# A change to a kernel

A Trainium2 kernel in raw Bass. Each change is traced through the code before it is run; then its result is given, and at the end why.

## The inputs

From the reference program:

~~~python
D_MODEL = 1024
BATCH = 1
SEQ = 512
DEPTH = 2
HEAD_DIM = 64
N_HEADS = D_MODEL // HEAD_DIM
N_KV_HEADS = 4
GRID_W = 64
NA_ROWS_MAX = 8
NA_COLS = 16
WINDOW = 128
BLOCK = 128
N_BUCKETS = 32
MAX_EXACT = 8
MAX_DISTANCE = 128
D_FF = 4 * D_MODEL
N_MIXERS = 2
N_A_LAYERS = (DEPTH + 1) // 2
N_B_LAYERS = DEPTH // 2
EPS = 1e-6
kernel_name = "hybrid_natten_swa_sqrelu_encoder"
_drawn_inputs = setup_inputs
def setup_inputs(seed: int = 0) -> dict:
    key = jax.random.key(seed)
    ks = jax.random.split(key, 14)
    f32 = jnp.float32
    D = D_MODEL
    kvd = N_KV_HEADS * HEAD_DIM
    res_scale = (2 * DEPTH) ** -0.5
    return {
        "x": jax.random.normal(ks[0], (BATCH, SEQ, D), f32),
        "mix_norm": 1.0 + 0.01 * jax.random.normal(ks[1], (DEPTH, D), f32),
        "mlp_norm": 1.0 + 0.01 * jax.random.normal(ks[2], (DEPTH, D), f32),
        "final_norm": 1.0 + 0.01 * jax.random.normal(ks[3], (D,), f32),
        "na_w_qkv": jax.random.normal(ks[4], (N_A_LAYERS, D, 3 * D), f32) * D ** -0.5,
        "na_rpb": 0.1 * jax.random.normal(ks[5], (N_A_LAYERS, N_HEADS, 2 * NA_ROWS_MAX - 1, 2 * NA_COLS - 1), f32),
        "na_w_o": jax.random.normal(ks[6], (N_A_LAYERS, D, D), f32) * D ** -0.5 * res_scale,
        "swa_w_qkv": jax.random.normal(ks[7], (N_B_LAYERS, D, D + 2 * kvd), f32) * D ** -0.5,
        "swa_sinks": 0.5 * jax.random.normal(ks[8], (N_B_LAYERS, N_HEADS), f32),
        "swa_w_o": jax.random.normal(ks[9], (N_B_LAYERS, D, D), f32) * D ** -0.5 * res_scale,
        "t5_rel_table": 0.1 * jax.random.normal(ks[10], (N_BUCKETS, N_HEADS), f32),
        "mlp_w_in": jax.random.normal(ks[11], (DEPTH, D, D_FF), f32) * D ** -0.5,
        "mlp_w_out": jax.random.normal(ks[12], (DEPTH, D_FF, D), f32) * D_FF ** -0.5 * res_scale,
    }
def setup_inputs(seed=0):
    import zlib
    import numpy as np
    out = dict(_drawn_inputs(seed))
    spreads = {}
    factors = {'mix_norm': 8.0,
     'mlp_norm': 6.749,
     'final_norm': 36.432,
     'na_rpb': 7.66,
     'swa_sinks': 8.0,
     't5_rel_table': 33.43}
    for name, (base, spread) in spreads.items():
        noise = np.random.default_rng([zlib.crc32(name.encode()), seed]).standard_normal(out[name].shape)
        drawn = base * np.exp(spread * noise) if base else spread * noise
        out[name] = __import__('jax').numpy.asarray(drawn.astype(out[name].dtype))
    for name, factor in factors.items():
        out[name] = (out[name] * factor).astype(out[name].dtype)
    return out
~~~

## The kernel

This version passes the check below. Parts that the changes do not touch are left out, as marked.

~~~python
import numpy as np
from contextlib import ExitStack
import concourse.bass as bass
from concourse import mybir
F32 = mybir.dt.float32
F32R = mybir.dt.float32r
ALU = mybir.AluOpType
ACT = mybir.ActivationFunctionType
P = 128
D, SEQ, FF = 1024, 512, 4096
HD, HEADS, KV = 64, 16, 4
ROWS, COLS = 8, 64
NA_COLS = 16
KT = D // P
PAIRS = HEADS // 2
QT = SEQ // P
# ... lines 17 to 21 left out
QC = COLS // QT
# ... lines 23 to 30 left out
RELS = 2 * P + 1
T5_W = P - QC + BAND
UNIT = 6 * P
CH_NA, CH_NAO, CH_MLP0 = 0, 24, 32
CH_SW, CH_SWO, CH_MLP1 = 96, 108, 116
CHUNKS = 180
GR_NA, GR_NAO, GR_MLP0, GR_SW, GR_SWO, GR_MLP1 = 0, 24, 32, 80, 92, 100
# ... lines 38 to 43 left out
NA_EARLY = [(0, 8), (8, 14), (14, 20)]
SPLIT_AFTER = {0: 5, 2: 6, 5: 7, 6: 8, 7: 9}
UNITS_NA = 2 * PAIRS
TI_NA, TI_MLP0, TI_SW, TI_MLP1 = 0, 16, 48, 58
NORMS = 5
class At:
    def __init__(self, a, b=0, i=None):
        self.a, self.b, self.i = a, b, i
    def __add__(self, n):
        return At(self.a + n, self.b, self.i)
    def __mul__(self, n):
        return At(self.a * n, self.b * n, self.i)
    @property
    def v(self):
        return self.a if self.i is None or self.b == 0 else self.i * self.b + self.a
    @property
    def half(self):
        return At(self.a // 2, self.b // 2, self.i)
    @property
    def odd(self):
        return self.a % 2
def encoder(nc, xT, wstream, gains, rpb, sinks, rel_table, na_mask, onehot, out):
    t5_dram = nc.dram_tensor("t5_shifted", (QC, HEADS, T5_W), F32, kind="Internal").ap()
    rpb_dram = nc.dram_tensor("rpb_shifted", (QC, HEADS, RPB_R, BIASC), F32, kind="Internal").ap()
    with ExitStack() as ctx:
        def sb(name, shape, dt=F32):
            return ctx.enter_context(nc.sbuf_tensor(name, shape, dt))
        def sem(name):
            return ctx.enter_context(nc.semaphore(name))
        x = sb("x_res", [P, KT, SEQ])
        h_hi, h_lo = sb("h_hi", [P, KT, SEQ], F32R), sb("h_lo", [P, KT, SEQ], F32R)
        w_raw = sb("w_raw", [P, 2, CHUNK])
        w_hi, w_lo = sb("w_hi", [P, 2, CHUNK], F32R), sb("w_lo", [P, 2, CHUNK], F32R)
# ... lines 77 to 85 stand in the diff
        bias_m = sb("bias_masked", [P, 2, QT, WC, ROWS])
        rpb_pad = sb("rpb_pad", [HEADS, RPB_R, PITCH])
        onehot_sb = sb("onehot_sb", [32, RELS])
        sqsum = sb("sqsum", [P, SEQ])
        rstd = sb("rstd", [P, SEQ])
# ... lines 91 to 95 left out
        sink, nsink = sb("sink", [P, HEADS]), sb("nsink", [P, HEADS])
        table = sb("table", [32, HEADS])
        nmax, rsum = sb("nmax", [P, 2, QT]), sb("rsum", [P, 2, QT])
        esink, rden = sb("esink", [P, 2, QT]), sb("rden", [P, 2, 2, 2, 1])
        t5_row = vT[0:HEADS, :]
        sw_sink, sw_nsink = sb("sw_sink", [P, 2, 2]), sb("sw_nsink", [P, 2, 2])
# ... lines 102 to 109 stand in the diff
        rpb_landed, rpb_stored, t5_stored = sem("rpb_landed"), sem("rpb_stored"), sem("t5_stored")
        na_bias_landed = [sem("na_bias_landed0"), sem("na_bias_landed1")]
        t5_bias_landed = [sem("t5_bias_landed0"), sem("t5_bias_landed1")]
        y_stored, sinks_placed, rpb_stored_odd = sem("y_stored"), sem("sinks_placed"), sem("rpb_stored_odd")
        filled, pool_filled, ident_made = sem("filled"), sem("pool_filled"), sem("ident_made")
        t5_product, t5_cleared, t5_made = sem("t5_product"), sem("t5_cleared"), sem("t5_made")
        nsink_made = sem("nsink_made")
        w_hi_made, w_split, w_used = sem("w_hi_made"), sem("w_split"), sem("w_used")
        acc_taken = sem("acc_taken")
        early_done = sem("early_done")
        squared, tile_hi, tile_split = sem("squared"), sem("tile_hi"), sem("tile_split")
        x_prepared, h_split, sq_cleared = sem("x_prepared"), sem("h_split"), sem("sq_cleared")
        stat_done, std_made, rstd_made = sem("stat_done"), sem("std_made"), sem("rstd_made")
        bias_made, logits_begun = sem("bias_made"), sem("logits_begun")
        scores_done, logits_made, probs_made = sem("scores_done"), sem("logits_made"), sem("probs_made")
# ... lines 125 to 131 stand in the diff
        half_tokens = [slice(0, SEQ // 2), slice(SEQ // 2, SEQ)]
        last_stats = [misc_ps[:].rearrange("p a b -> p (a b)")[:, 0:SEQ // 2],
                      pt_ps[:, 0:2, :].rearrange("p a b -> p (a b)")]
        LAST_G = GR_MLP1 + 24 + HALF + KT - 1
        def f32(ap):
            return ap.bitcast(F32)
# ... lines 138 to 141 left out
        def in_tiles(t):
            return t.rearrange("p (j r c) -> p j r c", j=QT, c=QC)
        def by_tile(t):
            return t.rearrange("p (r j c) -> p j r c", j=QT, c=QC)
        def window(j):
            return slice(WIN0[j] * ROWS, (WIN0[j] + WC) * ROWS)
# ... lines 148 to 153 stand in the diff
            at = (n % 2) * UNIT + blocks * P * hh
            return probs[:, at:at + blocks * P]
        def half_tiles(t, g):
            return by_tile(t)[:, 2 * g:2 * g + 2, :, :]
        def half_blocks(t, hh):
            return t[:, 256 * hh:256 * (hh + 1)]
        def sw_unit_by(p, n, by):
            return p + (n + by) // 4, (n + by) % 4
        def sw_bank(g):
            return misc_ps if g else o_ps
# ... lines 164 to 167 left out
        def _(sp):
            def load_weights(c):
                if c.a >= 2 or c.b:
                    sp.wait_ge(w_split, (c + -1).v)
                sp.dma_start(w_raw[:, c.odd, :], wstream[c.v]).then_inc(w_landed[c.odd], 16)
# ... lines 173 to 183 left out
            for c in range(0, QC, 2):
                sp.dma_start(rpb_dram[c], rpb_pad[:, :, QC - 1 - c:QC - 1 - c + BIASC]).then_inc(rpb_stored, 16)
# ... lines 186 to 195 left out
        def _(pool):
            nc.gpsimd.memset(rpb_pad[:], 0.0).then_inc(pool_filled, 1)
            nc.gpsimd.memset(ident[:], 0.0).then_inc(pool_filled, 1)
            pool.wait_ge(pool_filled, 2)
# ... lines 200 to 208 stand in the diff
            def load_na_bias(pair):
                heads = bass.ds((pair * 2).v, 2)
                if pair.a >= 2 or pair.b:
                    pool.wait_ge(bias_made, (pair * 2 + -2).v)
                for r in range(ROWS):
                    pool.dma_start(bias[QC * r:QC * (r + 1), pair.odd, :, :],
                                   rpb_dram[:, heads, ROWS - 1 - r:RPB_R - r, :].rearrange("c h r u -> c h (r u)")
                                   ).then_inc(na_bias_landed[pair.odd], 16)
            def masked_bias(pair, g):
                if g == 0:
                    pool.wait_ge(na_bias_landed[pair.odd], ((pair.half + 1) * (16 * ROWS)).v)
                if pair.a >= 1 or pair.b:
                    pool.wait_ge(logits_made, (pair * 2 + (g - 1)).v)
                for i in range(4):
                    rows, j = bias[:, pair.odd, i // 2, :].rearrange("p (r u) -> p r u", u=BIASC), 2 * g + i % 2
                    ins = nc.gpsimd.tensor_tensor(bias_m[:, g, i, :, :].rearrange("p c r -> p r c"),
                                                  rows[:, :, U0[j]:U0[j] + WC],
                                                  mask[:, j:j + 1, :].to_broadcast([P, ROWS, WC]), ALU.add)
                ins.then_inc(bias_made, 1)
            def load_t5_bias(pair):
                heads = bass.ds((pair * 2).v, 2)
                for a in range(P // QC):
                    at = P - QC - QC * a
                    pool.dma_start(bias[QC * a:QC * (a + 1), pair.odd, :, :], t5_dram[:, heads, at:at + BAND]
                                   ).then_inc(t5_bias_landed[pair.odd], 16)
            def place_sinks(pair):
                heads = bass.ds((pair * 2).v, 2)
                nc.gpsimd.tensor_copy(sw_sink[:, pair.odd, :], sink[:, heads])
                nc.gpsimd.tensor_copy(sw_nsink[:, pair.odd, :], nsink[:, heads]).then_inc(sinks_placed, 1)
# ... lines 238 to 246 stand in the diff
                    pair = At(n, 2, i)
                    load_na_bias(pair + 1)
                    masked_bias(pair, 0)
                    masked_bias(pair, 1)
# ... lines 251 to 253 left out
            for q in range(QC):
                pool.dma_start(t5_dram[q], t5_row[:, QC - 1 - q:QC - 1 - q + T5_W]).then_inc(t5_stored, 16)
            pool.wait_ge(bias_made, HEADS)
            pool.wait_ge(t5_stored, 16 * QC)
# ... lines 258 to 261 left out
            with pool.Fori(1, PAIRS // 2) as i:
                for n in range(2):
                    pair = At(n, 2, i)
                    pool.wait_ge(probs_made, (pair * 4 + (UNITS_NA - 4)).v)
# ... lines 266 to 269 left out
        def _(pe):
# ... lines 271 to 278 left out
            def part(c, g, tile, ks, k0=0, first=True, last=True, taken=False):
# ... lines 280 to 283 left out
                for k in ks:
                    b = slice(k * P, (k + 1) * P)
                    ins = product(acc[g.odd][:], (w_hi[:, c.odd, b], w_lo[:, c.odd, b]), tile(k0 + k),
# ... lines 287 to 290 left out
            def early_part(ch, gr, heads_before, start, stop):
                heads = 0
                for n in range(start, stop):
# ... lines 294 to 303 left out
                    bank = acc[g][:] if g < 2 else s_ps[:, g - 2, :]
                    odd = (ch + c) % 2
                    ins = product(bank, (w_hi[:, odd, b], w_lo[:, odd, b]), u_tile(k), k == 0, k == KT - 1)
# ... lines 307 to 319 left out
            def transpose_v(blocks):
                for n, src in enumerate(blocks):
                    ins = nc.tensor.transpose(misc_ps[:, n, :], src, ident[:])
                ins.then_inc(vt_done, 1)
            def head_products(dst, queries, keys):
                parts = (((u_hi, k_hi), True, False), ((u_hi, k_lo), False, False), ((u_lo, k_hi), False, True))
                for (a, b), start, stop in parts:
                    for hh in range(2):
                        s = slice(HD * hh, HD * (hh + 1))
                        ins = nc.tensor.matmul(dst(hh), a[s, queries[0], queries[1]], b[s, keys[0], keys[1]],
                                               start=start, stop=stop)
                return ins
            def na_scores(p, g):
                unit = p * 2 + g
                if unit.a >= 1:
                    pe.wait_ge(logits_made, unit.v)
                for jj in range(2):
                    j = 2 * g + jj
                    ins = head_products(lambda hh: s_ps[:, hh, 256 * jj:256 * (jj + 1)],
                                        (8 + p.odd, slice(P * j, P * (j + 1))), (p.odd, window(j)))
                ins.then_inc(scores_done, 1)
            def na_transpose(p, g):
                unit = p * 2 + g
                pe.wait_ge(probs_made, (unit + 1).v)
                if unit.a >= 1:
                    pe.wait_ge(pt_split, unit.v)
                for j in range(QT):
                    for b in range(2):
                        ins = nc.tensor.transpose(pt_ps[:, 2 * j + b, :], na_probs[:, j, b * P:(b + 1) * P],
                                                  ident[:])
                ins.then_inc(pt_done, 1)
            def values(dst, tiles, v_blocks, hh):
# ... lines 352 to 358 stand in the diff
                                           start=b == 0, stop=b == last)
                    if not b:
                        low()
                return ins
            def transpose_o(done, bank):
                pe.wait_ge(o_summed, (done + 1).v)
# ... lines 365 to 385 stand in the diff
            def na_step(m, dense=True, attend=True, before=True):
                p, c, g = m + -1, m * 3 + CH_NA, m * 3 + GR_NA
                def dense_part(n, half=None):
                    if dense and m.a == 0 and n == 0:
                        part_after_norm(c, g, 0)
                    elif dense:
                        part(c + n, g + n, h_tile, ALL if half is None else ALL[4 * half:4 * half + 4])
                    else:
                        start, stop = NA_EARLY[n]
                        middle = (start + stop) // 2
                        early_part(CH_NAO, GR_NAO, 0, middle if half == 1 else start, middle if half == 0 else stop)
# ... lines 397 to 406 stand in the diff
                if attend:
                    na_transpose(p, 0)
                    na_v_blocks(p, 1)
                    na_scores(p, 1)
                dense_part(1)
# ... lines 412 to 426 stand in the diff
                    part(At(ch + EARLY + n), At(gr + EARLY + n), u_tile, ALL, taken=True)
                for n in range(2, 4):
                    part(At(ch + EARLY + n), At(gr + EARLY + n), u_tile, ALL)
            def last_group(split):
                pe.wait_ge(tile_split, split + HALF)
                for n, t in enumerate(half_tokens):
                    pe.wait_ge(acc_taken, LAST_G + n - 1)
                    bank = acc[1 - n][:, t]
                    for c in range(2):
                        if n == 0:
                            pe.wait_ge(w_split, CHUNKS - 1 + c)
                        for k in range(BLOCKS):
# ... lines 439 to 441 left out
                            ins = product(bank, (w_hi[:, c, b], w_lo[:, c, b]), (u_hi[:, kk, t], u_lo[:, kk, t]),
# ... lines 443 to 447 left out
                    ins.then_inc(w_used, 1)
# ... lines 449 to 488 left out
            def sw_transpose(p, n):
                unit = sw_unit(p, n)
# ... lines 491 to 493 left out
                for hh in range(2):
                    for b in range(SW_BLOCKS[n][1]):
                        ins = nc.tensor.transpose(pt_ps[:, at, :], sw_probs(n, hh)[:, b * P:(b + 1) * P], ident[:])
                        at += 1
                ins.then_inc(pt_done, 1)
            def sw_values(p, n):
# ... lines 500 to 503 left out
                for hh in range(2):
                    ins = values(sw_bank(n // 2)[:, 2 * hh + n % 2, :], range(nb * hh, nb * hh + nb),
# ... lines 506 to 512 left out
            def sw_step(m, before=True, last=None):
                p, c, g = m + -1, m + (CH_SW + 4), m + (GR_SW + 4)
                def dense_part(n):
                    if last == 8:
                        early_part(CH_SWO, GR_SWO, HEADS, n + 4, n + 5)
                    elif n < 4:
                        part(c, g, h_tile, [4 + n])
                    elif last == 7:
                        early_part(CH_SWO, GR_SWO, HEADS, n - 4, n - 3)
                    else:
                        part(c + 1, g + 1, h_tile, [n - 4])
# ... lines 524 to 538 left out
            na_step(At(0), attend=False)
            na_step(At(1), before=False)
            with pe.Fori(0, 3) as i:
                for n in range(2):
# ... lines 543 to 551 stand in the diff
            part(At(CH_SW + 2), At(GR_SW + 2), h_tile, ALL)
            sw_v_blocks(0)
            part(At(CH_SW + 3), At(GR_SW + 3), h_tile, ALL)
            part(At(CH_SW + 4), At(GR_SW + 4), h_tile, ALL)
            sw_v_blocks(1)
            part(At(CH_SW + 5), At(GR_SW + 5), h_tile, range(4))
            pe.wait_ge(v_split, UNITS_NA + 2)
# ... lines 559 to 572 left out
        def _(act):
            def split_weights(c):
                if c.a >= 2:
                    act.wait_ge(w_used, (c + -1).v)
                act.wait_ge(w_landed[c.odd], ((c.half + 1) * 16).v)
                nc.scalar.copy(w_hi[:, c.odd, :], w_raw[:, c.odd, :]).then_inc(w_hi_made, 1)
# ... lines 579 to 591 left out
            def load_sqrt():
                nc.scalar.activation(one[:, 0:1], ones[:, 0:1], ACT.Sqrt)
            def deviation(n):
                act.wait_ge(stat_done, n + 1)
                nc.scalar.activation(rstd[:], flat(misc_ps[:]), ACT.Sqrt, bias=eps[:], scale=1.0 / D
                                     ).then_inc(std_made, 1)
            def tile_high(g, e, dst, square=None, order=None):
                act.wait_ge(acc_taken, (g + 1).v)
                src = scaled[:, e.odd, :]
                if square is not None:
                    nc.scalar.activation(src, src, ACT.Square).then_inc(squared, 1)
                    act.wait_ge(squared, (square + 1).v)
                if order is not None:
                    dst, src = order[0](dst), order[1](src)
                nc.scalar.copy(dst, src).then_inc(tile_hi, 1)
            def v_high(batch, dst):
                act.wait_ge(vt_done, (batch + 1).v)
                nc.scalar.copy(dst, misc_ps[:].rearrange("p n (h d) -> p n h d", h=2)).then_inc(v_hi_made, 1)
            def exponent(src, slot, i):
                return nc.scalar.activation(src, src, ACT.Exp, bias=nmax[:, slot, i:i + 1], scale=-1.0,
                                            accum_out=rsum[:, slot, i:i + 1])
# ... lines 613 to 657 stand in the diff
            def output_projection(ch, gr, norm):
                split_weights(At(ch + EARLY))
                for k in range(KT):
                    prepare_x(norm, At(k), lambda: act.wait_ge(acc_taken, gr + k + 1))
                    if k in SPLIT_AFTER:
                        split_weights(At(ch + SPLIT_AFTER[k]))
                load_sqrt()
# ... lines 665 to 709 left out
            def sw_exp(p, n, hh):
# ... lines 711 to 713 left out
                else:
                    act.wait_ge(logits_made, (sw_unit(p, n) + 1).v)
                ins = exponent(sw_probs(n, hh), g, 2 * hh + n % 2)
                if hh == 1:
                    ins.then_inc(probs_made, 1)
            def sw_sinks(p, g):
                if g == 0:
                    act.wait_ge(sinks_placed, (p + 1).v)
                for hh in range(2):
                    s = slice(2 * hh, 2 * hh + 2)
                    ins = nc.scalar.activation(esink[:, g, s], nmax[:, g, s], ACT.Exp, bias=sw_sink[:, p.odd, hh:hh + 1])
                ins.then_inc(esink_made, 1)
# ... lines 726 to 732 stand in the diff
                    sw_exp(p, n, 0)
                    if n == 0 and before:
                        sw_o_high(p + -1, 0)
                    if n == 2 and before:
# ... lines 737 to 750 left out
            for k in range(KT):
                prepare_x(0, At(k), lambda: act.wait_ge(x_landed[k], 16))
                if k == 5:
                    split_weights(At(1))
            na_step(At(0), attend=False)
            na_step(At(1), before=False)
            with act.Fori(0, 3) as i:
# ... lines 758 to 763 stand in the diff
            deviation(2)
            split_weights(At(CH_SW + 2))
            tile_high(At(GR_SW), At(TI_SW), k_hi[:, 0, :])
            split_weights(At(CH_SW + 3))
# ... lines 768 to 786 left out
        def _(dve):
            def split_weights(c):
                dve.wait_ge(w_hi_made, (c + 1).v)
                nc.vector.tensor_tensor(w_lo[:, c.odd, :], w_raw[:, c.odd, :], f32(w_hi[:, c.odd, :]),
                                        ALU.subtract).then_inc(w_split, 1)
# ... lines 792 to 809 left out
            def scale(c, g, dst, factor, op=ALU.mult, order=lambda t: t):
# ... lines 811 to 817 left out
            def tile_low(e, dst, hi, order=(lambda t: t, lambda t: t)):
                dve.wait_ge(tile_hi, (e + 1).v)
                nc.vector.tensor_tensor(order[0](dst), order[1](scaled[:, e.odd, :]), order[0](f32(hi)),
                                        ALU.subtract).then_inc(tile_split, 1)
            def v_low(batch, s):
                dve.wait_ge(v_hi_made, (batch + 1).v)
                nc.vector.tensor_tensor(v_lo[:, s, :, :], misc_ps[:].rearrange("p n (h d) -> p n h d", h=2),
                                        f32(v_hi[:, s, :, :]), ALU.subtract).then_inc(v_split, 1)
            def pt_low(unit, blocks):
                dve.wait_ge(pt_hi_made, (unit + 1).v)
                nc.vector.tensor_tensor(pt_lo[:, 0:blocks, :], pt_ps[:, 0:blocks, :], f32(pt_hi[:, 0:blocks, :]),
                                        ALU.subtract).then_inc(pt_split, 1)
            def o_sum(done, unit, g, bank, dens):
                dve.wait_ge(pv_done, (unit + 1).v)
                parts = bank[:].rearrange("p i (t d) -> p i d t", t=2)
                dens(g)
                nc.vector.tensor_reduce(o_raw[:].rearrange("p h j d -> p (h j) d"), parts, mybir.AxisListType.X, ALU.add).then_inc(o_added, 1)
# ... lines 835 to 859 stand in the diff
            def na_logits(p, g):
                unit = p * 2 + g
                dve.wait_ge(scores_done, (unit + 1).v)
                dve.wait_ge(bias_made, (unit + 1).v)
                if unit.a >= 1:
                    dve.wait_ge(pt_done, unit.v)
                dve.sem_inc(logits_begun, 1)
# ... lines 867 to 894 stand in the diff
                    tile_low(e, k_lo[:, m.odd, :], k_hi[:, m.odd, :], (by_column, tokens))
                if attend:
                    if not dense:
                        split_weights(At(CH_NAO + 2))
# ... lines 899 to 904 left out
            def add_to_x(c, g, k):
                dve.wait_ge(w_used, (c + 1).v)
                nc.vector.tensor_tensor(x[:, k.v, :], acc[g.odd][:], x[:, k.v, :], ALU.add).then_inc(acc_taken, 1)
            def add_early(ch, done_before, k):
# ... lines 909 to 912 left out
                bank = acc[k][:] if k < 2 else s_ps[:, k - 2, :]
                nc.vector.tensor_tensor(x[:, k, :], bank, x[:, k, :], ALU.add).then_inc(acc_taken, 1)
            def output_projection(ch, gr, norm):
                def add(k):
                    if k < EARLY:
                        add_early(ch, 0 if norm == 1 else EARLY - 1, k)
                    else:
                        add_to_x(At(ch + k), At(gr + k), At(k))
                split_weights(At(ch + EARLY))
                add(0)
                for k in range(KT):
                    if k < EARLY - 1:
                        add(k + 1)
                    elif k >= EARLY:
                        add(k)
                    finish_x(norm, At(k))
                    if k in SPLIT_AFTER:
                        split_weights(At(ch + SPLIT_AFTER[k]))
            def last_norm():
                def add(n):
# ... lines 933 to 936 left out
                def reciprocal(n):
                    t = half_tokens[n]
                    dve.wait_ge(std_made, NORMS + n)
                    nc.vector.reciprocal(rstd[:, t], rstd[:, t]).then_inc(rstd_made, 1)
                    dve.wait_ge(rstd_made, NORMS + n)
# ... lines 942 to 988 left out
            def sw_logits(p, n):
                unit = sw_unit(p, n)
                dve.wait_ge(scores_done, (unit + 1).v)
                if n == 0:
                    dve.wait_ge(t5_bias_landed[p.odd], ((p.half + 1) * (16 * P // QC)).v)
                    dve.wait_ge(sinks_placed, (p + 1).v)
                dve.wait_ge(pt_done, (unit + -1).v)
# ... lines 996 to 998 left out
                for hh in range(2):
                    ins = logits(sw_probs(n, hh), s_ps[:, hh, 0:nb * P], bias[:, p.odd, hh, at:at + nb * P], sw_nsink[:, p.odd, hh:hh + 1],
                                 n // 2, 2 * hh + n % 2)
                    if hh == 0:
                        ins.then_inc(first_logits, 1)
                ins.then_inc(logits_made, 1)
            def sw_o_sum(p, g):
                done = p * 2 + (HEADS + g)
                def dens(g):
                    dve.wait_ge(esink_made, (p * 2 + (g + 1)).v)
                    nc.vector.tensor_tensor(dens_of(rden, g), rsum[:, g, :], esink[:, g, :], ALU.add).then_inc(den_made, 1)
                    made = p * 4 + (HEADS + 2 * g)
                    dve.wait_ge(den_made, (made + 1).v)
                    nc.vector.reciprocal(dens_of(rden, g), dens_of(rden, g)).then_inc(den_made, 1)
                    dve.wait_ge(den_made, (made + 2).v)
                o_sum(done, sw_unit(p, 2 * g + 1), g, sw_bank(g), dens)
# ... lines 1015 to 1021 stand in the diff
                tile_low(m + (TI_SW + 2), u_lo[:, 8 + m.odd, :], u_hi[:, 8 + m.odd, :])
            def sw_step(m, before=True, dense=True):
                p = m + -1
                for n in range(4):
                    sw_logits(p, n)
                    if n == 0 and before:
                        sw_o_low(p + -1, 0)
                    if n == 1 and before:
                        sw_o_sum(p + -1, 1)
                    if n == 2 and before:
# ... lines 1032 to 1041 stand in the diff
                        split_weights(m + (CH_SW + 5))
                    if n == 3 and not dense:
                        split_weights(m + (CH_SW + 6))
            nc.vector.memset(ones[:], 1.0).then_inc(filled, 1)
# ... lines 1046 to 1054 left out
            dve.wait_ge(consts_landed, 16 * 2)
            nc.vector.tensor_scalar(nsink[:], sink[:], -1.0, None, ALU.mult).then_inc(nsink_made, 1)
# ... lines 1057 to 1065 left out
            nc.vector.tensor_copy(t5_row[:, P - 1:P - 1 + RELS], flat(misc_ps[:])[0:HEADS, 0:RELS]).then_inc(t5_made, 1)
# ... lines 1067 to 1171 left out
~~~

## The check

Each version is built for the chip and then run in the instruction-level simulator with its race detector on. The run must end, and the outputs must be finite and agree with the reference within bounds. A version can fail by a data race, a semaphore race, a deadlock, NaN or inf, wrong values, a read of memory that it has not written, or a refusal by the build. The simulator fills memory that was never written with NaN and refuses most reads of bytes that still belong to an earlier tile.

## Change 1, to the kernel above

~~~diff
--- before.py
+++ after.py
@@ -77,9 +77,11 @@
         u_hi, u_lo = sb("u_hi", [P, HALF, SEQ], F32R), sb("u_lo", [P, HALF, SEQ], F32R)
         k_hi, k_lo = sb("k_hi", [P, 2, SEQ], F32R), sb("k_lo", [P, 2, SEQ], F32R)
         v_parts = sb("v_parts", [P, 8, 2, 2, HD], F32R)
-        v_hi, v_lo = v_parts[:, :, :, 0, :], v_parts[:, :, :, 1, :]
+        v_quarters = v_parts[:].rearrange("p n h t d -> p n (h t) d")
+        v_hi, v_lo = v_quarters[:, :, 0:4:3, :], v_quarters[:, :, 1:3, :]
         o_raw, o_tok = sb("o_raw", [P, 2, 2, HD]), sb("o_tok", [P, 2, 2, HD])
-        pt_hi, pt_lo = sb("pt_hi", [P, 8, P], F32R), sb("pt_lo", [P, 8, P], F32R)
+        pt_parts = sb("pt_parts", [P, 2, 8, P], F32R)
+        pt_hi, pt_lo = pt_parts[:, 0, :, :], pt_parts[:, 1, :, :]
         bias = sb("bias_pairs", [P, 2, 2, BAND])
         probs = sb("probs", [P, 2 * UNIT])
         vT = sb("vT", [P, SEQ])
@@ -102,8 +104,8 @@
         acc = [ctx.enter_context(nc.psum_tensor(f"acc{n}", [P, SEQ], F32)) for n in range(2)]
         s_ps = ctx.enter_context(nc.psum_tensor("s_ps", [P, 2, 512], F32))
         pt_ps = ctx.enter_context(nc.psum_tensor("pt_ps", [P, 8, P], F32))
-        o_ps = ctx.enter_context(nc.psum_tensor("o_ps", [P, QT, P], F32))
-        misc_ps = ctx.enter_context(nc.psum_tensor("misc_ps", [P, QT, P], F32))
+        om_ps = ctx.enter_context(nc.psum_tensor("om_ps", [P, 2, QT, P], F32))
+        o_ps, misc_ps = om_ps[:, 0, :, :], om_ps[:, 1, :, :]
         w_landed = [sem("w_landed0"), sem("w_landed1")]
         x_landed = [sem(f"x_landed{k}") for k in range(KT)]
         gain_landed, consts_landed, table_landed = sem("gain_landed"), sem("consts_landed"), sem("table_landed")
@@ -125,7 +127,8 @@
         pt_done, pt_hi_made, pt_split, pv_done = sem("pt_done"), sem("pt_hi_made"), sem("pt_split"), sem("pv_done")
         o_added, o_summed, ot_done, esink_made = sem("o_added"), sem("o_summed"), sem("ot_done"), sem("esink_made")
         vt_done, v_hi_made, v_split = sem("vt_done"), sem("v_hi_made"), sem("v_split")
-        den_made = sem("den_made")
+        den_made, exp_made, na_first_logits = sem("den_made"), sem("exp_made"), sem("na_first_logits")
+        o_shifted = sem("o_shifted")
         first_logits = sem("first_logits")
         o_hi_made, o_split = sem("o_hi_made"), sem("o_split")
         y_made = sem("y_made")
@@ -148,6 +151,9 @@
         def flat(t):
             return t.rearrange("p a b -> p (a b)")
         last_square = probs[:, SEQ:2 * SEQ]
+        o_far = o_raw[:].rearrange("p h j d -> p (h j d)").rearrange("p (j n) -> p j n", j=2)
+        o_t = o_tok[:].rearrange("p h j d -> p (h j d)").rearrange("p (j n) -> p j n", j=2)
+        TOP, BOTTOM = slice(0, HD), slice(HD, P)
         na_probs = probs[:, 0:QT * ROWS * WC].rearrange("p (j n) -> p j n", j=QT)
         def sw_probs(n, hh):
             blocks = SW_BLOCKS[n][1]
@@ -200,9 +206,6 @@
             nc.gpsimd.affine_select(out=ident[:], in_=ident[:], compare_op=ALU.not_equal, fill=1.0, base=0,
                                     pattern=[[-1, P]], channel_multiplier=1).then_inc(ident_made, 1)
             pool.dma_start(mask[:], na_mask).then_inc(consts_landed, 16)
-            pool.dma_start(sink[:], sinks.partition_broadcast(P)).then_inc(consts_landed, 16)
-            pool.dma_start(table[:], rel_table).then_inc(table_landed, 16)
-            pool.dma_start(onehot_sb[:], onehot).then_inc(table_landed, 16)
             pool.wait_ge(rpb_landed, 16)
             for c in range(1, QC, 2):
                 pool.dma_start(rpb_dram[c], rpb_pad[:, :, QC - 1 - c:QC - 1 - c + BIASC]).then_inc(rpb_stored_odd, 16)
@@ -238,9 +241,12 @@
             pool.wait_ge(rpb_stored, 16 * QC // 2)
             pool.wait_ge(rpb_stored_odd, 16 * QC // 2)
             load_na_bias(At(0))
+            load_na_bias(At(1))
+            pool.dma_start(sink[:], sinks.partition_broadcast(P)).then_inc(consts_landed, 16)
+            pool.dma_start(table[:], rel_table).then_inc(table_landed, 16)
+            pool.dma_start(onehot_sb[:], onehot).then_inc(table_landed, 16)
             pool.wait_ge(consts_landed, 16 * 2)
             masked_bias(At(0), 0)
-            load_na_bias(At(1))
             masked_bias(At(0), 1)
             with pool.Fori(0, PAIRS // 2 - 1) as i:
                 for n in range(1, 3):
@@ -352,7 +358,8 @@
                 last = len(tiles) - 1
                 for b, (t, n) in enumerate(zip(tiles, v_blocks)):
                     def low():
-                        nc.tensor.matmul(dst[:, 0:HD], pt_lo[:, t, :], v_hi[:, n, hh, :], start=False, stop=False)
+                        nc.tensor.matmul(dst[:, HD * hh:HD * (hh + 1)], pt_lo[:, t, :], v_hi[:, n, hh, :], start=False,
+                                         stop=False)
                     if b:
                         low()
                     ins = nc.tensor.matmul(dst, pt_hi[:, t, :], v_parts[:, n, hh, :, :].rearrange("p a b -> p (a b)"),
@@ -365,21 +372,27 @@
                 for jj in range(2):
                     ins = nc.tensor.transpose(bank[:, jj, :], o_tok[:, jj, :, :].rearrange("p a b -> p (a b)"), ident[:])
                 ins.then_inc(ot_done, 1)
+            def outputs_read(units):
+                pe.wait_ge(o_summed, units.v)
             def na_values(p, g):
                 unit = p * 2 + g
                 pe.wait_ge(pt_split, (unit + 1).v)
-                pe.wait_ge(v_split, (unit + 1).v)
+                pe.wait_ge(v_split, (p * 2 + 2).v)
                 if unit.a >= 1:
-                    pe.wait_ge(o_split, unit.v)
-                for i in range(4):
-                    hh, j = i // 2, 2 * g + i % 2
-                    ins = values(o_ps[:, i, :], [2 * i, 2 * i + 1], [2 * j, 2 * j + 1], hh)
+                    outputs_read(unit)
+                for jj in range(2):
+                    for hh in range(2):
+                        for b in range(2):
+                            ins = nc.tensor.matmul(om_ps[:, jj, 2 * hh:2 * hh + 2, :],
+                                                   v_parts[:, 2 * (2 * g + jj) + b, hh, :, :].rearrange("p a b -> p (a b)"),
+                                                   pt_parts[:, :, 2 * (2 * hh + jj) + b, :], start=b == 0, stop=b == 1)
                 ins.then_inc(pv_done, 1)
             def na_v_blocks(p, batch):
                 if batch == 0:
                     pe.wait_ge(acc_taken, (p * 3 + (GR_NA + 3)).v)
                     if p.a >= 1:
                         pe.wait_ge(v_split, (p * 2).v)
+                        outputs_read(p * 2)
                 else:
                     pe.wait_ge(v_split, (p * 2 + 1).v)
                 transpose_v([vT[:, window(2 * batch + j)][:, P * b:P * (b + 1)] for j in range(2) for b in range(2)])
@@ -397,10 +410,8 @@
                 if attend:
                     pe.wait_ge(tile_split, (p * 2 + (TI_NA + 2)).v)
                     na_scores(p, 0)
+                    dense_part(0, 0)
                     na_v_blocks(p, 0)
-                if attend and before:
-                    dense_part(0, 0)
-                    transpose_o(p * 2 + -1, o_ps)
                     dense_part(0, 1)
                 else:
                     dense_part(0)
@@ -412,15 +423,13 @@
                 if attend:
                     na_values(p, 0)
                     na_transpose(p, 1)
-                    dense_part(2, 0)
-                    transpose_o(p * 2, o_ps)
-                    dense_part(2, 1)
+                dense_part(2)
+                if attend:
                     na_values(p, 1)
-                else:
-                    dense_part(2)
             def output_projection(ch, gr, heads_before, start, bank):
                 early_part(ch, gr, heads_before, start, LAST_OUT)
-                transpose_o(At(heads_before + HEADS - 1), bank)
+                if bank is not None:
+                    transpose_o(At(heads_before + HEADS - 1), bank)
                 early_part(ch, gr, heads_before, LAST_OUT, len(EARLY_BLOCKS))
                 for n in range(2):
                     pe.wait_ge(acc_taken, gr + n + 1)
@@ -543,9 +552,10 @@
                     na_step(At(2 + n, 2, i))
             na_step(At(8), dense=False)
             pe.wait_ge(table_landed, 16 * 2)
+            outputs_read(At(UNITS_NA))
             nc.tensor.matmul(flat(misc_ps[:])[0:HEADS, 0:RELS], table[:], onehot_sb[:], start=True,
                              stop=True).then_inc(t5_product, 1)
-            output_projection(CH_NAO, GR_NAO, 0, NA_EARLY[-1][1], o_ps)
+            output_projection(CH_NAO, GR_NAO, 0, NA_EARLY[-1][1], None)
             mlp(CH_MLP0, GR_MLP0, TI_MLP0, 1)
             part_after_norm(At(CH_SW), At(GR_SW), 2)
             part(At(CH_SW + 1), At(GR_SW + 1), h_tile, ALL)
@@ -613,45 +623,62 @@
             def pt_high(unit, blocks):
                 act.wait_ge(pt_done, (unit + 1).v)
                 nc.scalar.copy(pt_hi[:, 0:blocks, :], pt_ps[:, 0:blocks, :]).then_inc(pt_hi_made, 1)
-            def o_high(done, tile, g, grid, bank):
-                act.wait_ge(ot_done, (done + 1).v)
-                dst, src = u_hi[:, tile.v, :], bank[:, 0:2, :]
-                if grid:
-                    dst, src = half_tiles(dst, g), src.rearrange("p j (r c) -> p j r c", c=QC)
-                else:
-                    dst, src = half_blocks(dst, g), flat(src)
-                nc.scalar.copy(dst, src).then_inc(o_hi_made, 1)
+            def na_o_shift(p, g):
+                unit = p * 2 + g
+                act.wait_ge(pv_done, (unit + 1).v)
+                if unit.a >= 1:
+                    act.wait_ge(o_summed, unit.v)
+                nc.scalar.copy(o_far[TOP, :, :], om_ps[BOTTOM, :, 0, :])
+                nc.scalar.copy(o_far[BOTTOM, :, :], om_ps[TOP, :, 2, :]).then_inc(o_shifted, 1)
             def na_o_high(p, g):
-                o_high(p * 2 + g, p, g, True, o_ps)
+                unit = p * 2 + g
+                act.wait_ge(o_summed, (unit + 1).v)
+                nc.scalar.copy(half_tiles(u_hi[:, p.v, :], g),
+                               o_t.rearrange("p j (r c) -> p j r c", c=QC)).then_inc(o_hi_made, 1)
             def na_exp(p, g):
                 unit = p * 2 + g
-                act.wait_ge(logits_made, (unit + 1).v)
+                act.wait_ge(na_first_logits, (unit + 1).v)
                 for i in range(4):
+                    if i == 2:
+                        act.wait_ge(logits_made, (unit + 1).v)
                     ins = exponent(na_probs[:, i, :], g, i)
+                ins.then_inc(exp_made, 1)
+            def na_normalise(p, g):
+                unit = p * 2 + g
+                act.wait_ge(den_made, (unit + 1).v)
+                for i in range(4):
+                    ins = nc.scalar.activation(na_probs[:, i, :], na_probs[:, i, :], ACT.Copy,
+                                               scale=rden[:, g, i // 2, i % 2, :])
                 ins.then_inc(probs_made, 1)
             def na_step(m, dense=True, attend=True, before=True):
                 p, c, g = m + -1, m * 3 + CH_NA, m * 3 + GR_NA
                 if attend:
-                    v_high(p * 2, v_hi[:, 0:4, :, :])
+                    if before:
+                        na_o_shift(p + -1, 1)
                     na_exp(p, 0)
                     if before:
                         na_o_high(p + -1, 1)
+                    na_normalise(p, 0)
+                    v_high(p * 2, v_hi[:, 0:4, :, :])
+                if dense and m.a == 0:
+                    load_sqrt()
+                    deviation(0)
+                if attend:
+                    pt_high(p * 2, 8)
+                    v_high(p * 2 + 1, v_hi[:, 4:8, :, :])
                 if dense:
-                    if m.a == 0:
-                        load_sqrt()
-                        deviation(0)
                     split_weights(c + 2)
                     tile_high(g, m * 2 + TI_NA, u_hi[:, 8 + m.odd, :], order=(in_tiles, by_tile))
                 if attend:
-                    pt_high(p * 2, 8)
-                    v_high(p * 2 + 1, v_hi[:, 4:8, :, :])
                     na_exp(p, 1)
+                    na_normalise(p, 1)
                 if dense:
                     split_weights(c + 3)
                     tile_high(g + 1, m * 2 + (TI_NA + 1), k_hi[:, m.odd, :], order=(by_column, tokens))
                 if attend:
                     if not dense:
                         split_weights(At(CH_NAO + 2))
+                    na_o_shift(p, 0)
                     pt_high(p * 2 + 1, 8)
                     na_o_high(p, 0)
                 split_weights(c + 4 if dense else At(CH_NAO + 3))
@@ -726,7 +753,8 @@
             def sw_pt_high(p, n):
                 pt_high(sw_unit(p, n), 2 * SW_BLOCKS[n][1])
             def sw_o_high(p, g):
-                o_high(p * 2 + (HEADS + g), p, g, False, sw_bank(g))
+                act.wait_ge(ot_done, (p * 2 + (g + 1)).v)
+                nc.scalar.copy(half_blocks(u_hi[:, p.v, :], g), flat(sw_bank(g)[:, 0:2, :])).then_inc(o_hi_made, 1)
             def sw_step(m, before=True, dense=True):
                 p = m + -1
                 for n in range(4):
@@ -758,6 +786,7 @@
                 for n in range(2):
                     na_step(At(2 + n, 2, i))
             na_step(At(8), dense=False)
+            na_o_shift(At(7), 1)
             na_o_high(At(7), 1)
             output_projection(CH_NAO, GR_NAO, 1)
             mlp(CH_MLP0, GR_MLP0, TI_MLP0, 0, 1)
@@ -835,25 +864,28 @@
                 dve.wait_ge(o_added, (done + 1).v)
                 nc.vector.tensor_tensor(o_tok[:].rearrange("p j h d -> p h j d"), o_raw[:],
                                         rden[:, g, :, :, :].to_broadcast([P, 2, 2, HD]), ALU.mult).then_inc(o_summed, 1)
-            def o_low(done, tile, g, grid, bank):
-                dve.wait_ge(o_hi_made, (done + 1).v)
-                hi, lo, src = f32(u_hi[:, tile.v, :]), u_lo[:, tile.v, :], bank[:, 0:2, :]
-                if grid:
-                    hi, lo = half_tiles(hi, g), half_tiles(lo, g)
-                    src = src.rearrange("p j (r c) -> p j r c", c=QC)
-                else:
-                    hi, lo, src = half_blocks(hi, g), half_blocks(lo, g), flat(src)
-                nc.vector.tensor_tensor(lo, src, hi, ALU.subtract).then_inc(o_split, 1)
             def dens_of(t, g):
                 return t[:, g, :, :, :].rearrange("p a b c -> p (a b c)")
+            def na_inverse(p, g):
+                unit = p * 2 + g
+                dve.wait_ge(exp_made, (unit + 1).v)
+                nc.vector.reciprocal(dens_of(rden, g), rsum[:, g, :]).then_inc(den_made, 1)
             def na_o_sum(p, g):
                 unit = p * 2 + g
-                def dens(g):
-                    nc.vector.reciprocal(dens_of(rden, g), rsum[:, g, :]).then_inc(den_made, 1)
-                    dve.wait_ge(den_made, (unit + 1).v)
-                o_sum(unit, unit, g, o_ps, dens)
+                dve.wait_ge(pv_done, (unit + 1).v)
+                dve.wait_ge(o_shifted, (unit + 1).v)
+                nc.vector.tensor_tensor(o_t[TOP, :, :], om_ps[TOP, :, 0, :], o_far[TOP, :, :], ALU.add)
+                nc.vector.tensor_tensor(o_t[BOTTOM, :, :], om_ps[BOTTOM, :, 3, :], o_far[BOTTOM, :, :],
+                                        ALU.add).then_inc(o_added, 1)
+                dve.wait_ge(o_added, (unit + 1).v)
+                nc.vector.tensor_tensor(o_t[TOP, :, :], om_ps[TOP, :, 1, :], o_t[TOP, :, :], ALU.add)
+                nc.vector.tensor_tensor(o_t[BOTTOM, :, :], om_ps[BOTTOM, :, 2, :], o_t[BOTTOM, :, :],
+                                        ALU.add).then_inc(o_summed, 1)
             def na_o_low(p, g):
-                o_low(p * 2 + g, p, g, True, o_ps)
+                unit = p * 2 + g
+                dve.wait_ge(o_hi_made, (unit + 1).v)
+                nc.vector.tensor_tensor(half_tiles(u_lo[:, p.v, :], g), o_t.rearrange("p j (r c) -> p j r c", c=QC),
+                                        half_tiles(f32(u_hi[:, p.v, :]), g), ALU.subtract).then_inc(o_split, 1)
             def logits(dst, scores, add, start, slot, i):
                 return nc.vector.tensor_tensor_reduce(out=dst, in0=scores, in1=add, scale=-1.0, scalar=start,
                                                       op0=ALU.add, op1=ALU.min, accum_out=nmax[:, slot, i:i + 1])
@@ -867,28 +899,34 @@
                 for i in range(4):
                     ins = logits(na_probs[:, i, :], s_ps[:, i // 2, 256 * (i % 2):256 * (i % 2 + 1)],
                                  bias_m[:, g, i, :, :].rearrange("p c r -> p (c r)"), -LOWEST, g, i)
+                    if i == 1:
+                        ins.then_inc(na_first_logits, 1)
                 ins.then_inc(logits_made, 1)
             def na_step(m, dense=True, attend=True, before=True):
                 p, c, g = m + -1, m * 3 + CH_NA, m * 3 + GR_NA
                 if attend:
+                    na_logits(p, 0)
                     if before:
                         na_o_sum(p + -1, 1)
-                    na_logits(p, 0)
-                    v_low(p * 2, slice(0, 4))
+                    na_inverse(p, 0)
                     if before:
                         na_o_low(p + -1, 1)
+                    v_low(p * 2, slice(0, 4))
                 if dense:
                     if m.a == 0:
                         reciprocal_deviation(0)
                     e = m * 2 + TI_NA
                     scale_tile(c, g, e, HD ** -0.5)
-                    split_weights(c + 2)
-                    tile_low(e, u_lo[:, 8 + m.odd, :], u_hi[:, 8 + m.odd, :], (in_tiles, by_tile))
                 if attend:
+                    na_logits(p, 1)
                     pt_low(p * 2, 8)
                     v_low(p * 2 + 1, slice(4, 8))
-                    na_logits(p, 1)
                 if dense:
+                    split_weights(c + 2)
+                if attend:
+                    na_inverse(p, 1)
+                if dense:
+                    tile_low(e, u_lo[:, 8 + m.odd, :], u_hi[:, 8 + m.odd, :], (in_tiles, by_tile))
                     e = m * 2 + (TI_NA + 1)
                     scale_tile(c + 1, g + 1, e, 1.0)
                     split_weights(c + 3)
@@ -1015,7 +1053,9 @@
             def sw_pt_low(p, n):
                 pt_low(sw_unit(p, n), 2 * SW_BLOCKS[n][1])
             def sw_o_low(p, g):
-                o_low(p * 2 + (HEADS + g), p, g, False, sw_bank(g))
+                dve.wait_ge(o_hi_made, (p * 2 + (HEADS + g + 1)).v)
+                nc.vector.tensor_tensor(half_blocks(u_lo[:, p.v, :], g), flat(sw_bank(g)[:, 0:2, :]),
+                                        half_blocks(f32(u_hi[:, p.v, :]), g), ALU.subtract).then_inc(o_split, 1)
             def scale_queries(m):
                 scale_tile(m + (CH_SW + 4), m + (GR_SW + 4), m + (TI_SW + 2), HD ** -0.5)
             def queries_low(m):
@@ -1032,10 +1072,10 @@
                         sw_o_low(p + -1, 1)
                     if n == 2 and dense:
                         scale_queries(m)
+                    if n == 3 and dense:
+                        queries_low(m)
                     if n == 3:
                         sw_o_sum(p, 0)
-                    if n == 3 and dense:
-                        queries_low(m)
                     if before or n >= 1:
                         sw_pt_low(*sw_unit_by(p, n, -1))
                     if n == 0:
~~~

### Trace

1. Hunks in order.
- `v_hi`/`v_lo` become quarters 0,3 and 1,2 of `v_parts`. `pt_hi`/`pt_lo` become halves of `pt_parts`.
- `om_ps` [P,2,4,128] spans two banks; `o_ps` and `misc_ps` are its halves.
- New semaphores are `exp_made`, `na_first_logits` and `o_shifted`; new views are `o_far` and `o_t`.
- Pool: the sink, table and onehot loads move behind both bias loads.
- PE: `low()` gets a column choice; `outputs_read` and a new `na_values` are added; NA transposes of o go; the t5 product gains a wait.
- ACT: shift, `na_o_high`, split exp and normalise; `sw_o_high` counts `ot_done` from zero.
- DVE: `na_inverse`, two-stage `na_o_sum`, new order in `na_step`; `queries_low` is moved.

2. Space. `pt_parts` and `v_parts` keep their sizes. PSUM holds acc 2, s_ps 2, pt_ps 2 and om_ps 2, which is 8 banks.

3. Is the V layout consistent? Quarter = 2h+t. `0:4:3` picks (h0,t0) and (h1,t1); `1:3` picks (h0,t1) and (h1,t0). Head 0 is [hi|lo] and head 1 is [lo|hi]. The stationary operand is 128 columns of (t d), and the moving one is `pt_parts[:, :, tile, :]`, [128,2,128]. Output is 128 partitions by 256 fp32 in bank jj.
- Head 0, column block 0: TOP v_hi·pt_hi, BOTTOM v_lo·pt_hi. Block 1: TOP v_hi·pt_lo.
- Head 1, block 2: TOP v_lo·pt_hi, BOTTOM v_hi·pt_hi. Block 3: BOTTOM v_hi·pt_lo.

`o_far[TOP]` takes BOTTOM of block 0 and `o_far[BOTTOM]` takes TOP of block 2. DVE adds blocks 0 and 1 on top, 3 and 2 at the bottom. All three products per head are present once.

4. Indices. Transposes put probability i, block b, at tile 2i+b, with i = 2hh+jj. `2 * (2 * hh + jj) + b` agrees. V block `2 * (2 * g + jj) + b` is the old 2j+b. For g=1, jj=1, b=1 this is block 7. Output partitions are (head, d) and columns are queries, the form the removed transpose gave. `o_t` viewed as j, r, c matches `half_tiles`.

5. Accumulation bits. In bank jj, head 0 runs b=0 then b=1, and only then head 1 starts. The Trainium skill's PSUM page says a first_mm matmul clears bits of the whole bank but no data; head 0's group is already closed, so nothing is lost. In SW, `low()` adds pt_lo·v_hi in half hh, and `o_sum` reduces over t, so either half serves.

6. Operand rules. Each DVE add has one PSUM input and one SBUF input. The ACT shift reads partitions 64..127 and writes 0..63 and the reverse, starting on quadrant boundaries; the operands each carry their own start. Copy with a `[P,1]` scale uses the affine the ScalarE page describes. `rden[:, g, i // 2, i % 2, :]` is flat element i of `dens_of`, matching `rsum[:, g, i]`.

7. Bank `misc_ps` now takes both V transposes and outputs. `na_v_blocks(p,0)` waits `outputs_read(p * 2)`: p=1 needs 2, p=7 needs 14, all earlier units. Batch 1 waits `v_split` 2p+1. `na_values(p,0)` waits `v_split` 2p+2, so batch 1 has been read before its bank is overwritten. Unit 2p+1 waits `o_summed` 2p+1. That count follows `o_shifted`, so it covers ACT's reads too, and ACT and DVE never read om_ps together.

8. pt and V overwrite. `pt_high` waits `pt_done` only. Can it overwrite `pt_hi` under the previous values? ACT runs `na_o_shift` first: before `pt_high(2p+1)` it waits `pv_done` 2p+1, and before `pt_high(2p)` it waits 2p. `v_high(2p)` is behind the same wait, and `pt_low`/`v_low` follow ACT's counts.

9. SBUF reuse. `o_far` rewriting waits `o_summed` of the unit before. `o_t` is rewritten after `na_o_low`, which waited `o_hi_made`. The two-stage sum has the `o_added` wait. `rsum` is rewritten after ACT waited `den_made`; `rden` is rewritten after `pt_done`, hence after normalise. The last exp raises `exp_made`, and ACT's `den_made` wait orders exp before normalise.

10. Counts. `den_made` gains one per NA unit, 16, as SW's `HEADS` expects; `o_added`, `o_summed`, `o_hi_made` and `o_split` also give 16. `ot_done` gets no NA increments, and `sw_o_high` waits 2p+g+1, from 1 to 16.

11. Deadlock, a step of p=1 (m=2, c=6).
- PE runs scores 2, half of part 6, V transpose, other half, transpose 2, V batch 1, scores 3, part 7, values 2, transpose 3, part 8, values 3.
- DVE runs logits 2, sum 1, inverse 2, low, v_low, scale, logits 3, pt_low, v_low, split 8, inverse 3.
- ACT's shift 1 needs only values 1. `outputs_read` 2 needs sum 1, which needs scores 2, already issued. ACT split 8 needs `w_used` 7, part 6. DVE split 8 follows ACT's V batch 1 copy. Inverse 3 precedes `tile_low`, so normalise 3 is not held. Shift 2 needs values 2, whose inputs DVE has already made.

The cycle is open. Step m=1 skips the previous-unit work on ACT and DVE; the last unit gets its shift after `na_step(At(8))`.

12. Pool. Sink and mask both feed `consts_landed`, and both users wait for the full 32. The moved loads have no direct wait on DVE, and pair 1 has no buffer wait.

13. t5 product. `outputs_read(At(UNITS_NA))` needs `na_o_sum(7,1)`. DVE's copy out of `misc_ps` needs the product. If DVE ran that copy before the last sum, there would be a cycle. The order lies in left-out lines 1057 to 1171, so it cannot be closed here. PE issues values 15 before the product, so a sum placed first is satisfiable.

14. SW order. `queries_low` before `sw_o_sum(p, 0)` waits only for ACT's tile copy. ACT's `sw_o_high` for that sum comes in the next step, so no printed line closes a loop.

15. Weighing. Layout, counts and bank reuse all close. The riskiest new access is `na_values` writing the `misc_ps` bank, closed by `pe.wait_ge(v_split, (p * 2 + 2).v)` and `outputs_read`. The remaining doubt is the unseen DVE order around the t5 copy, which could only give a hang. The forecast is a pass.

Verdict before the run: it passes the check (chance of passing: 73 in 100).

### Result

The version failed with a data race.

~~~text
RaceCondition: Single-core race (core 0)
WRITE(o_tok) without proper synchronization with prior op READ(o_tok) which is DVE instruction #64, but this WRITE is only synchronized with DVE instructions through #63.
Prior Instruction I-5113 : DVE TensorTensor wait:S[o_hi_made]>=1 out=[dt.float32r@u_lo_set:[[8192, 128], [16, 2], [64, 8], [1, 16]]] in=[dt.float32@o_tok_set:[[256, 128], [1, 256]], dt.float32@u_hi_set:[[8192, 128], [16, 2], [64, 8], [1, 16]]] op=AluOpType.subtract  update:S[o_split]++1
Current Instruction I-5139 : DVE TensorTensor wait:S[o_shifted]>=R[DVE_tmp_5129] out=[dt.float32@o_tok_set:[[256, 64], [1, 256]]] in=[dt.float32@om_ps_set:[[1024, 64], [512, 2], [1, 128]], dt.float32@o_raw_set:[[256, 64], [1, 256]]] op=AluOpType.add 
~~~

## Trying a fix

The prior instruction is the subtract of `na_o_low` for unit 0: it waits `o_hi_made` 1, reads all of `o_tok` and raises `o_split`. The current one waits `o_shifted`, reads `om_ps` and writes 64 partitions of `o_tok`: the first add of `na_o_sum` for unit 1. Both run on DVE. The add waits only `pv_done` and `o_shifted`, and neither covers that read. Before the change PE's `na_values` waited `o_split` of the earlier unit, so `pv_done` carried it. The change replaced that wait with `outputs_read`, which counts `o_summed`, raised before the read. Step 9 took `o_hi_made` for cover, but that orders ACT's read, not DVE's own. The first add has to wait for `o_split` to reach `unit`. Waiting on DVE leaves PE free, as the change intends.

~~~diff
--- before.py
+++ after.py
@@ -875,4 +875,6 @@
                 dve.wait_ge(pv_done, (unit + 1).v)
                 dve.wait_ge(o_shifted, (unit + 1).v)
+                if unit.a >= 1:
+                    dve.wait_ge(o_split, unit.v)
                 nc.vector.tensor_tensor(o_t[TOP, :, :], om_ps[TOP, :, 0, :], o_far[TOP, :, :], ALU.add)
                 nc.vector.tensor_tensor(o_t[BOTTOM, :, :], om_ps[BOTTOM, :, 3, :], o_far[BOTTOM, :, :],
~~~

Each NA unit raises `o_split` once, so the count `unit` covers every earlier `na_o_low`; the guard skips only unit 0, since unit offsets in the loop begin at 1. That subtract already stands earlier on DVE and its inputs do not depend on the new sum, so no cycle arises in the printed order. The main risk is hidden: the left-out place of the last sum relative to the t5 copy could hang, because PE waits `outputs_read(At(UNITS_NA))` before the product. Chance of passing: 82 in 100.

The patched version passed the check.

The run confirms that the wait on `o_split` cures the fault for the check, and that no hang follows at the t5 product; it was not run on a chip. No part of the change is given up, and no printed line shows another place to mend.

One reading needs care. Before the change `pv_done` carried no DVE read of `o_tok`: `o_low` read `bank[:, 0:2, :]`.

## Why change 1 failed

The rule comes from the message: DVE program order does not count as completion. A DVE read of a buffer has to be covered by a wait or an explicit drain before the next write, even on that same engine. The message counts how far in DVE's instructions the write is synchronised, and that count stops one short of the read.

Before the change DVE did not read `o_tok` in `o_low`, which took its source from the PSUM bank. PE's transposes read `o_tok`, and the `o_split` wait in `na_values` led on to `pv_done`. The change moved the read to DVE and dropped that wait at the same time.

On a chip the result is likely unharmed (not run): the Trainium skill's PSUM page makes VectorE's queue strict FIFO, and the four reductions of `na_logits(p, 0)` stand between the pair. The same-engine hazard that its VectorE page measures is a read after a write, gone after one intervening DVE op; here a write follows a read.

On a chip. Only the checker objects to this; by the code and the pages no harm to the result on a chip follows (not run).

The trace in hindsight. The trace's forecast was wrong. Step 9 went wrong: "`o_t` is rewritten after `na_o_low`, which waited `o_hi_made`". The step took issue order on DVE for completion.

The printed code showed the gap. The subtract's own increment is `.then_inc(o_split, 1)`, and the new `na_o_sum` waits on `pv_done`, `o_shifted` and later `o_added`, never on `o_split`. The same function waits on `o_added` between its own two DVE stages, a sign that DVE order alone is not relied on.

Step 7 covered `outputs_read` for the PSUM bank only. It did not list what the replaced `o_split` wait had also ordered. Step 15 therefore named the PSUM bank as the riskiest access and left the reuse of `o_tok` unweighed. The t5 hang held open in step 13 does not occur: the patched version ran to its end with that part untouched.

To carry over. When a change drops a semaphore wait or adds a read of a reused buffer, check that a wait, direct or through other engines, or an explicit drain leads from the completion of that read to the next write of the buffer, even when both are on the same engine.
